# Two transformer layers: windowed and latent attention, product-key experts, gated FFN

A Trainium2 kernel in Tile, and a series of changes to it. Each change is traced through the code, then its result is given.

The kernel keeps the 512 tokens as four blocks of 128 partitions and runs two layers: the first pairs window and latent attention with a product-key expert layer, the second pairs attention and pooling with a gated feed-forward part. `Stream` loads weights into a ring of `wr` tiles and splits each into a high and a low part, and `mm3` multiplies the parts in three matmuls that accumulate in PSUM. The first layer's modulation values are columns of `mod`: the first 16 come from a loop over `k`, and the others from the generator `ada_rest`, which is advanced while attention runs. The expert layer picks keys in `level1` and `level2`, then handles token block 0 by indirect row loads in `gather` and the other three blocks densely through `u_side`, `weigh` and `v_side`. Recorded tile accesses order the engines, and a tile whose tag has no free slot waits until an earlier tile of that tag is released.

## The inputs

The reference program's inputs, by name, type and shape:

~~~text
x: float32 [1, 512, 1024]
c: float32 [1, 1024]
w_ada: float32 [1, 1024, 6144]
b_ada: float32 [1, 6144]
w_in: float32 [1, 1024, 1184]
swa_sink: float32 [1, 8]
mla_q_norm: float32 [1, 256]
w_mla_q_up: float32 [1, 256, 768]
mla_kv_norm: float32 [1, 128]
w_mla_kv_up: float32 [1, 128, 1024]
out_norm_swa: float32 [1, 512]
out_norm_mla: float32 [1, 512]
w_out: float32 [1, 1024, 1024]
w_peer_query: float32 [1, 1024, 2048]
peer_sub_keys: float32 [1, 8, 2, 128, 128]
peer_expert_u: float32 [1, 16384, 1024]
peer_expert_v: float32 [1, 16384, 1024]
final_norm: float32 [1024]
norm1_g_2: float32 [1, 1024]
w_in_2: float32 [1, 1024, 1280]
q_norm_g_2: float32 [1, 64]
k_norm_g_2: float32 [1, 64]
pool_w_2: float32 [1, 4, 128, 128]
pool_b_2: float32 [1, 4, 128]
pool_scale_2: float32 [1, 512]
w_out_2: float32 [1, 1024, 1024]
norm2_g_2: float32 [1, 1024]
w_gate_2: float32 [1, 1024, 2816]
w_up_2: float32 [1, 1024, 2816]
w_down_2: float32 [1, 2816, 1024]
~~~

## The kernel

This version passes the check below. Parts that the changes do not touch are left out, as marked.

~~~python
from contextlib import ExitStack
import numpy as np
import concourse.bass as bass
import concourse.tile as tile
from concourse import mybir
from concourse._compat import with_exitstack
FT = mybir.dt.float32
FR = mybir.dt.float32r
F16 = mybir.dt.float16
BF = mybir.dt.bfloat16
I32 = mybir.dt.int32
U32 = mybir.dt.uint32
AF = mybir.ActivationFunctionType
OP = mybir.AluOpType
AX = mybir.AxisListType
PSUM = bass.MemoryType.PSUM
P = 128
S = 512
D = 1024
NB = S // P
KD = D // P
EPS = 1e-6
NEG = -1e30
LOWEST = -3.0e38
FF = 2816
NF = FF // P
THETA = 10000.0
TD = S - P
CH = (44, 42, 42)
RING = 65
GS = 8
GU = 16
GSCALE = 4096.0
WR, WH, SD = 4, 5, 2
RB = 1
ACT_OJ = 3
SH_BUILD, SH_EARLY, SH_MID, SH_LATE = 1.0, 1.0, 3.0, 3.0
V_BADA = 0
V_QN = 48
V_KVN = 50
V_ON = 51
V_N1 = 59
V_QG = 67
V_KG = 68
V_PB = 69
V_PS = 73
V_N2 = 77
V_SINK = 85
NVEC = 93
C_ID, C_RS, C_RM, C_RA, C_BD, C_MASK = 0, 128, 256, 384, 512, 640
NCONST = 640 + 384
class Stream:
    def __init__(self, nc, pool):
        self.nc, self.pool, self.items, self.out, self.raw = nc, pool, [], {}, {}
        self.d = self.s = 0
    def add(self, key, src, dest=None, lo=None):
        self.items.append((key, src, dest, lo))
    def _load(self):
        key, src, _, _ = self.items[self.d]
        n = src.shape[1]
        raw = self.pool.tile([P, 512], FT, name=f"wr{self.d}", tag="wr", bufs=WR)
        self.nc.sync.dma_start(raw[:, :n], src)
        self.raw[self.d] = raw[:, :n]
        self.d += 1
    def _split(self):
# ... lines 66 to 71 left out
        if dest is None:
            hi = self.pool.tile([P, 512], FR, name=f"wh{i}", tag="wh", bufs=WH)[:, :n]
            lo = self.pool.tile([P, 512], FR, name=f"wl{i}", tag="wl", bufs=WH)[:, :n]
        else:
            hi, lo = dest()
        self.nc.scalar.activation(hi, raw, AF.Copy)
        (lo_eng or self.nc.vector).tensor_tensor(lo, raw, hi.bitcast(FT), op=OP.subtract)
        self.out[key] = (hi, lo)
        self.s += 1
    def fill(self):
        while self.d < min(self.s + WR, len(self.items)):
            self._load()
    def upto(self, key, ahead=SD):
        i = next(n for n, it in enumerate(self.items) if it[0] == key)
        while self.s <= min(i + ahead, len(self.items) - 1):
            if self.items[self.s][2] is not None and self.s > i:
                break
            self._split()
        self.fill()
    def get(self, key, ahead=SD):
        self.upto(key, ahead)
        return self.out.pop(key)
@with_exitstack
def body(ctx, tc, a):
    nc = tc.nc
    V, A, G, T = nc.vector, nc.scalar, nc.gpsimd, nc.tensor
    def pool(st, name, bufs=1, side="left", **kw):
        return st.enter_context(tc.tile_pool(name=name, bufs=bufs, side=side, reuse_waits="tile", **kw))
    def psum(st, name, bufs=8):
        return pool(st, name, bufs, space=PSUM)
    keep = pool(ctx, "keep")
    small = pool(ctx, "small", 4)
    wst = pool(ctx, "wst")
    xd = nc.dram_tensor("x_mid", (S, D), FT, kind="Internal").ap()
    vec = keep.tile([P, NVEC], FT, name="vec")
    con = keep.tile([P, NCONST - 384], FT, name="con")
    ident = con[:, C_ID:C_ID + P]
    mod = keep.tile([P, 48], FT, name="mod")
    ones = keep.tile([P, 1], FT, name="ones")
    V.memset(ones, 1.0)
    ws = Stream(nc, wst)
    def rstd(ss, n, inv, nm):
        t = small.tile([P, n], FT, name=f"rs_t{nm}", tag=f"rs_t{n}")
        V.tensor_scalar(t, ss, inv, EPS, op0=OP.mult, op1=OP.add)
        return rsqrt(t, n, nm)
    def rsqrt(t, n, nm):
        r = small.tile([P, n], FT, name=f"rs_r{nm}", tag=f"rs_r{n}")
        u = small.tile([P, n], FT, name=f"rs_u{nm}", tag=f"rs_u{n}")
        V.tensor_scalar(u.bitcast(I32), t.bitcast(I32), 1, None, op0=OP.arith_shift_right)
        V.tensor_scalar(r.bitcast(I32), u.bitcast(I32), -1.0, float(0x5F3759DF), op0=OP.mult, op1=OP.add)
        for _ in range(3):
            V.tensor_mul(u, r, r)
            V.scalar_tensor_tensor(u, u, -0.5, t, op0=OP.mult, op1=OP.mult)
            V.scalar_tensor_tensor(r, u, 1.5, r, op0=OP.add, op1=OP.mult)
        return r
    def mm3(out, lh, ll, rh, rl, start, stop):
        T.matmul(out, lh, rh, start=start, stop=False)
        T.matmul(out, lh, rl, start=False, stop=False)
        T.matmul(out, ll, rh, start=False, stop=stop)
    def lin(pt, w, kt, o, xh, xl):
        for k in range(kt):
            wh, wl = w[k // 4]
            c = slice(k % 4 * P, (k % 4 + 1) * P)
            mm3(pt[:, o], wh[:, c], wl[:, c], xh(k), xl(k), k == 0, k == kt - 1)
    ALL = slice(0, S)
    def mod_row(ps, tag, row, c0, nm):
        for k0 in range(0, KD, 2):
            pt = ps.tile([P, 2 * P], FT, name=f"{nm}{k0}", tag=tag)
            for k in range(k0, k0 + 2):
                T.matmul(pt[:, (k - k0) * P:(k - k0 + 1) * P],
                         mod[:, c0 + k:c0 + k + 1].to_broadcast([P, P]), ident, start=True, stop=True)
            A.activation(row[:, k0 * P:(k0 + 2) * P], pt, AF.Copy)
    def transposed(pl, ps, xn, dst, gain, bias, nm, lo_eng=None, tag="ps"):
        for k0 in range(0, KD, 4):
            pt = ps.tile([P, 4, P], FT, name=f"{nm}pt{k0}", tag=tag)
            for k in range(4):
                T.transpose(pt[:, k], xn[:, (k0 + k) * P:(k0 + k + 1) * P], ident)
            t = pl.tile([P, 4, P], FT, name=f"{nm}t{k0}", tag="nt", bufs=2)
            for k in range(4):
                if bias is None:
                    V.tensor_scalar(t[:, k], pt[:, k], gain(k0 + k), None, op0=OP.mult)
                elif k % 2:
                    A.activation(t[:, k], pt[:, k], AF.Identity, scale=gain(k0 + k), bias=bias(k0 + k))
                else:
                    V.tensor_scalar(t[:, k], pt[:, k], gain(k0 + k), bias(k0 + k), op0=OP.mult, op1=OP.add)
            h, l = dst(k0)
            A.activation(h, t, AF.Copy)
            (lo_eng or V).tensor_tensor(l, t, h.bitcast(FT), op=OP.subtract)
    def attend(pl, ps, qf, kf, vf, pairs, scale, nm, done, mask=None, sink=None):
        units = [(j, b, e) for j in range(len(pairs)) for b in range(NB) for e in range(2)]
        st = {}
        def keys(b):
            return (max(b - 1, 0), min(b + 2, NB)) if mask is not None else (0, NB)
        def scores(u):
            j, b, e = units[u]
            h = pairs[j][e]
            k0, k1 = keys(b)
            n = (k1 - k0) * P
            sc = ps.tile([P, 512], FT, name=f"{nm}sc{u}", tag="sc", bufs=4)
# ... lines 171 to 180 left out
        def soft_max(u):
            s = st[u]
            h = pairs[units[u][0]][units[u][2]]
            mx = small.tile([P, 1], FT, name=f"{nm}mx{u}", tag="mx")
            V.tensor_reduce(mx, s["sc"][:, :s["n"]], axis=AX.X, op=OP.max)
            s["nm"] = small.tile([P, 1], FT, name=f"{nm}nm{u}", tag="nm")
            if sink is None:
                V.tensor_scalar(s["nm"], mx, -scale, None, op0=OP.mult)
            else:
                V.tensor_scalar(mx, mx, scale, sink[:, h:h + 1], op0=OP.mult, op1=OP.max)
                V.tensor_scalar(s["nm"], mx, -1.0, None, op0=OP.mult)
        def soft_exp(u):
            s = st[u]
            h = pairs[units[u][0]][units[u][2]]
            s["p"] = pl.tile([P, 512], FT, name=f"{nm}p{u}", tag="pp", bufs=5)
            s["rs"] = small.tile([P, 2], FT, name=f"{nm}rs{u}", tag="rs", bufs=6)
            A.activation(s["p"][:, :s["n"]], s["sc"][:, :s["n"]], AF.Exp, bias=s["nm"], scale=scale,
                         accum_out=s["rs"][:, 0:1])
            if sink is not None:
                A.activation(s["rs"][:, 1:2], sink[:, h:h + 1], AF.Exp, bias=s["nm"])
        def soft_norm(u):
            s = st[u]
            if sink is not None:
                V.tensor_add(s["rs"][:, 0:1], s["rs"][:, 0:1], s["rs"][:, 1:2])
            V.reciprocal(s["rs"][:, 0:1], s["rs"][:, 0:1])
            G.tensor_scalar(s["p"][:, :s["n"]], s["p"][:, :s["n"]], s["rs"][:, 0:1], 0.0, op0=OP.mult, op1=OP.add)
        def flip(u):
            s = st[u]
            s["pt"] = ps.tile([P, 512], FT, name=f"{nm}pt{u}", tag="pt", bufs=2)
            for c in range(0, s["n"], P):
                T.transpose(s["pt"][:, c:c + P], s["p"][:, c:c + P], ident)
        def evac(u):
            s = st[u]
            s["pT"] = pl.tile([P, 512], FT, name=f"{nm}pT{u}", tag="pT", bufs=4)
            if u % 3 == 0:
                V.tensor_copy(s["pT"][:, :s["n"]], s["pt"][:, :s["n"]])
            else:
                A.activation(s["pT"][:, :s["n"]], s["pt"][:, :s["n"]], AF.Copy)
        po = {}
        def values(u):
            j, b, _ = units[u]
            if b == 0:
                po[j] = ps.tile([P, S], FT, name=f"{nm}po{j}", tag="po", bufs=2)
            k0, k1 = keys(b)
            for kt in range(k0, k1):
                for e in range(2):
                    T.matmul(po[j][e * 64:(e + 1) * 64, b * P:(b + 1) * P], vf(kt, pairs[j][e]),
                             st[u + e]["pT"][:, (kt - k0) * P:(kt - k0 + 1) * P], start=kt == k0, stop=kt == k1 - 1)
            if b == NB - 1:
                done(j, po.pop(j))
            del st[u], st[u + 1]
        n = len(units)
        for u in range(-3, n + 2):
            if u + 3 < n:
# ... lines 235 to 247 left out
            yield
    def run(*gens):
        for g in gens:
            for _ in g:
                pass
    def rope(pl, ps, raw, rot, cos, sin, nm, rows=slice(0, P), tag="ps"):
        pr = ps.tile([P, S], FT, name=f"{nm}pr", tag=tag)
        T.matmul(pr, con[:, rot:rot + P], raw, start=True, stop=True)
        t = pl.tile([P, S], FT, name=f"{nm}rt", tag="rt", bufs=RB)
        u = pl.tile([P, S], FT, name=f"{nm}ru", tag="ru", bufs=RB)
        G.tensor_tensor(u[rows], raw[rows], cos[rows], op=OP.mult)
        V.tensor_mul(t[rows], pr[rows], sin[rows])
        V.tensor_add(t[rows], t[rows], u[rows])
        return t
# ... lines 262 to 273 left out
    def add_rows(key, src, ks):
        for k in ks:
            for n in range(2):
                cl = slice(n * 512, (n + 1) * 512)
                ws.add((key, k, n), src[k * P:(k + 1) * P, cl],
                       dest=lambda k=k, cl=cl: (wo[key, k][0][:, cl], wo[key, k][1][:, cl]))
    def rows_tiles(pl, key, ks):
        for k in ks:
            wo[key, k] = [pl.tile([P, D], FR, name=f"{key}{k}{c}") for c in "hl"]
    def take_rows(key, k):
        for n in range(2):
            ws.get((key, k, n), 0)
# ... lines 286 to 289 left out
    AHEAD = RING - CH[0]
    def add_u(b):
        for c in range(2):
            ws.add(("u", b, c), a["uT"][b][:, c * 512:(c + 1) * 512])
# ... lines 294 to 313 left out
    x = pool(rx, "x", side="right").tile([P, NB, D], FT, name="x")
    rm = ExitStack()
    mixT = pool(rm, "mixT", side="right").tile([P, 2, KD, S], FR, name="mixT")
# ... lines 317 to 321 left out
    cs = pa.tile([P, D], FT, name="cs")
    nc.scalar.dma_start(cs, a["c"].to_broadcast([P, D]))
    for b in range(NB):
        nc.sync.dma_start(x[:, b], a["x"][b * P:(b + 1) * P, :])
    nc.scalar.dma_start(vec, a["vecs"])
    nc.scalar.dma_start(con, a["consts"][:, :NCONST - 384])
    A.activation(cs, cs, AF.Silu)
    tabs = pq.tile([P, 2, S], FT, name="tabs")
    tabm = pa.tile([P, 3, S], FT, name="tabm")
    maskf = pq.tile([P, 384], FT, name="maskf")
# ... lines 332 to 334 left out
    maskb = pq.tile([P, 384], BF, name="maskb")
    identb = pq.tile([P, P], BF, name="identb")
    qs = pq.tile([P, 2, 4, S], FR, name="qs")
    ks = pq.tile([P, 2, S], FR, name="ks")
    va = pa.tile([P, NB, P], FT, name="va")
    def ada_dma(pl, m, eng, bufs):
        wa = pl.tile([P, D], FT, name=f"wa{m}", tag="wa", bufs=bufs)
        eng.dma_start(wa, a["w_adaT"][m * P:(m + 1) * P, :])
        return wa
    with ExitStack() as s1:
# ... lines 345 to 349 left out
        qa23["t"] = p0.tile([P, 2, KD, 256], FR, name="qa23")
        xnT = p0.tile([P, KD, S], FT, name="xnT")
        ss = small.tile([P, NB], FT, name="ss1", tag="ss4")
        for b in range(NB):
            sq = p0.tile([P, D], BF, name=f"sq1{b}", tag="xn", bufs=1)
# ... lines 355 to 357 left out
        for b in range(NB):
            xn = p0.tile([P, D], FT, name=f"xn{b}", tag="xn", bufs=1)
            V.tensor_scalar(xn, x[:, b], r1[:, b:b + 1], None, op0=OP.mult)
            for k0 in range(0, KD, 4):
                pt = ps.tile([P, 4, P], FT, name=f"xpt{b}_{k0}", tag="ps")
# ... lines 363 to 366 left out
        acc = [ps.tile([P, 512], FT, name=f"acc1{i}", tag="ps") for i in range(8)]
        for k in range(KD):
# ... lines 369 to 371 left out
            for m in (k, k + 8):
                w = was.pop(m)
                V.scalar_tensor_tensor(w, w, 1.0, cs, op0=OP.mult, op1=OP.mult, accum_out=mod[:, m:m + 1])
            V.tensor_add(mod[:, k:k + 9:8], mod[:, k:k + 9:8], vec[:, V_BADA + k:V_BADA + k + 9:8])
            V.tensor_scalar(mod[:, k + 8:k + 9], mod[:, k + 8:k + 9], 1.0, None, op0=OP.add)
            t = p0.tile([P, S], FT, name=f"h1{k}", tag="ht", bufs=2)
            V.tensor_scalar(t, xnT[:, k], mod[:, k + 8:k + 9], mod[:, k:k + 1], op0=OP.mult, op1=OP.add)
            A.activation(hT[:, k], t, AF.Copy)
            G.tensor_tensor(hl[:, k], t, hT[:, k].bitcast(FT), op=OP.subtract)
            w0 = ws.get(("in", k, 0), 1)
            w1 = ws.get(("in", k, 1), 1)
# ... lines 383 to 391 left out
        def raw_copy(pt, nm):
            raw = pb.tile([P, S], FT, name=nm, tag="raw", bufs=3)
            A.activation(raw, pt, AF.Copy)
            return raw
        def q_split(t, hi, lo, rows=slice(0, P)):
            A.activation(hi, t[rows], AF.Copy)
            G.tensor_tensor(lo, t[rows], hi.bitcast(FT), op=OP.subtract)
        raw_kr = raw_copy(acc[4], "rawkr")
        raw_ka = raw_copy(acc[5], "rawka")
        qa = {}
        for i in (2, 3):
            qa[i] = ps.tile([P, S], FT, name=f"qa{i}", tag="ps")
# ... lines 404 to 406 left out
            if i == 2:
                lss = small.tile([P, 2, NB], FT, name="lss", tag="lss")
                lj = pb.tile([P, 256], BF, name="lj", tag="lj", bufs=1)
# ... lines 410 to 412 left out
                lt = small.tile([P, 2, NB], FT, name="lt", tag="lt")
# ... lines 414 to 416 left out
                lat = p1.tile([P, NB, 384], FT, name="lat")
# ... lines 418 to 421 left out
        lT = p1.tile([P, 2, 3, S], FR, name="lT")
        for f in (2, 0, 1):
            pt = ps.tile([P, S], FT, name=f"lpt{f}", tag="ps")
            for b in range(NB):
                T.transpose(pt[:, b * P:(b + 1) * P], lat[:, b, f * P:(f + 1) * P], ident)
            g = vec[:, V_QN + f:V_QN + f + 1]
            A.activation(lT[:, 0, f], pt, AF.Copy, scale=g)
            V.scalar_tensor_tensor(lT[:, 1, f], pt, g, lT[:, 0, f].bitcast(FT), op0=OP.mult, op1=OP.subtract)
        s0.close()
        qm = pool(rp, "qm", side="right").tile([P, 8, S], FT, name="qm")
        vm = pool(rp, "vm", side="right").tile([P, NB, 512], FT, name="vm")
        pada = pool(rp, "pada", side="right")
        km = pool(rp, "km", side="right").tile([P, 8, S], FT, name="km")
        t = rope(pb, ps, raw_ka, C_RS, tabs[:, 0], tabs[:, 1], "ka")
        q_split(t, ks[:, 0], ks[:, 1])
        raws = {0: raw_copy(acc[6], "rawq0")}
        for i in range(4):
            if i < 3:
                raws[i + 1] = raw_copy(acc[7] if i == 0 else qa[i + 1], f"rawq{i + 1}")
            t = rope(pb, ps, raws[i], C_RS, tabs[:, 0], tabs[:, 1], f"q{i}")
            q_split(t, qs[:, 0, i], qs[:, 1, i])
            if i == 0:
                t = rope(pb, ps, raw_kr, C_RM, tabm[:, 1], tabm[:, 2], "kr", rows=slice(64, P))
                for h in range(8):
                    V.tensor_copy(km[64:, h], t[64:])
        for h in range(8):
            if h % 2 == 0:
                w = ws.get(("qup", h // 2))
            pt = ps.tile([P, S], FT, name=f"qu{h}", tag="ps")
            c = slice(h % 2 * 256, h % 2 * 256 + 256)
            lin(pt, [(w[0][:, c], w[1][:, c])], 2, ALL, lambda k: lT[:, 0, k], lambda k: lT[:, 1, k])
            V.tensor_mul(qm[:, h], pt, tabm[:, 0])
        for h in range(8):
            if h % 4 == 0:
                w = ws.get(("kup", h // 4))
            pt = ps.tile([P, S], FT, name=f"kup{h}", tag="ps")
            c = slice(h % 4 * P, (h % 4 + 1) * P)
            mm3(pt, w[0][:, c], w[1][:, c], lT[:, 0, 2], lT[:, 1, 2], True, True)
            A.activation(km[:64, h], pt[:64], AF.Copy)
        w = ws.get(("vup",))
        for b in range(NB):
            pt = ps.tile([P, 512], FT, name=f"vup{b}", tag="ps")
# ... lines 464 to 471 left out
    sums = small.tile([P, 2, NB], FT, name="sums", tag="sums")
    def attn_done(half, pc1):
        sq = pc1.tile([P, 4, S], FT, name=f"osq{half}", tag="osq")
        def done(j, po):
            f = 4 * half + j
            g = vec[:, V_ON + f:V_ON + f + 1]
            A.activation(mixT[:, 0, f], po, AF.Copy, scale=g)
            V.scalar_tensor_tensor(mixT[:, 1, f], po, g, mixT[:, 0, f].bitcast(FT), op0=OP.mult, op1=OP.subtract)
            A.activation(sq[:, j], po, AF.Square)
            if j == 3:
                pt = ps.tile([P, NB], FT, name=f"oss{half}", tag="po", bufs=2)
                for b in range(NB):
                    for i in range(4):
                        T.matmul(pt[:, b:b + 1], sq[:, i, b * P:(b + 1) * P], ones, start=i == 0, stop=i == 3)
                V.tensor_copy(sums[:, half], pt)
        return done
    def ada_rest(pl, ms, nm, bufs=2):
        prev = None
        if bufs == 1:
            for m in ms:
                w = ada_dma(pl, m, nc.gpsimd, 1)
                yield
                G.tensor_tensor(w, w, cs, op=OP.mult)
                yield
                A.activation(w, w, AF.Copy, accum_out=mod[:, m:m + 1])
                yield
            return
        for m in list(ms) + [None]:
            if m is not None:
                w = ada_dma(pl, m, nc.gpsimd, bufs)
                yield
            if prev is not None:
                G.tensor_tensor(prev[1], prev[1], cs, op=OP.mult)
                yield
                A.activation(prev[1], prev[1], AF.Copy, accum_out=mod[:, prev[0]:prev[0] + 1])
            if m is not None:
                prev = (m, w)
            yield
    def zip_run(main, side, every=1):
        n = 0
        for _ in main:
            n += 1
            if n % every == 0:
                next(side, None)
    ada = ada_rest(pada, range(16, 48), "a")
    zip_run(attend(pc, ps, lambda h: (qs[(h // 4) * 64:(h // 4) * 64 + 64, 0, h % 4],
                                      qs[(h // 4) * 64:(h // 4) * 64 + 64, 1, h % 4]),
                   lambda h: (ks[(h // 4) * 64:(h // 4) * 64 + 64, 0], ks[(h // 4) * 64:(h // 4) * 64 + 64, 1]),
                   lambda kt, h: va[:, kt, (h // 4) * 64:(h // 4) * 64 + 64],
                   [(j, j + 4) for j in range(4)], 64 ** -0.5, "sw", attn_done(0, pc1),
                   mask=(identb, maskb), sink=vec[:, V_SINK:V_SINK + 8]), ada)
    fa.close()
    rq.close()
# ... lines 525 to 529 left out
    def wo_loads():
        for k in range(4):
            for n in range(2):
                for _ in range(3):
                    yield
                ws.get(("wo", k, n), 0)
    wol = wo_loads()
    def both():
        while True:
            next(wol, None)
            next(ada, None)
            yield
    zip_run(attend(pc, ps, lambda h: (qm[:, h], None), lambda h: (km[:, h], None),
                   lambda kt, h: vm[:, kt, h * 64:(h + 1) * 64],
                   [(2 * j, 2 * j + 1) for j in range(4)], 96 ** -0.5, "ml", attn_done(1, pc1)), both())
    run(wol, ada)
    V.tensor_add(mod[:, 16:48], mod[:, 16:48], vec[:, V_BADA + 16:V_BADA + 48])
    V.tensor_scalar(mod[:, 32:40], mod[:, 32:40], 1.0, None, op0=OP.add)
    orr = rstd(sums.rearrange("p a b -> p (a b)"), 8, 1.0 / 512, "orr")
    fa.close()
    pps.close()
    rp.close()
# ... lines 552 to 555 left out
    ga = pd1.tile([P, D], FT, name="ga")
    mod_row(ps, "ps", ga, 16, "ga")
    rows_tiles(pd1, "wo", range(4, 8))
    for half in range(2):
        for b in range(NB):
# ... lines 561 to 563 left out
            for n in range(2):
                cl = slice(n * 512, (n + 1) * 512)
                pt = ps.tile([P, 512], FT, name=f"wo{half}{b}{n}", tag="ps")
# ... lines 567 to 570 left out
                t = pd.tile([P, 512], FT, name=f"wot{half}{b}{n}", tag="wot")
# ... lines 572 to 582 left out
    hD = pk.tile([P, 2, KD, TD], FR, name="hD")
    hn = pk.tile([P, D], FT, name="hn")
    gw0 = pk.tile([P, P], FT, name="gw0")
    idx = pk.tile([P, P], I32, name="idx")
    iT = pk.tile([P, 2, TD], F16, name="iT")
    iTn = pk.tile([P, TD], FT, name="iTn")
    gp = pk.tile([P, TD, 2], F16, name="gp")
    ioth = pk.tile([P, P], F16, name="ioth")
# ... lines 591 to 594 left out
    iotf = p1.tile([P, P], FT, name="iotf")
    G.iota(iotf, pattern=[[1, P]], base=0, channel_multiplier=0, allow_small_or_imprecise_dtypes=True)
    V.tensor_copy(ioth, iotf)
    h0 = p1.tile([P, 2, KD, P], FR, name="h0")
    gw = p1.tile([P, NB, P], FT, name="gw")
    ix = p1.tile([P, 2, NB, P], FT, name="ix")
    with ExitStack() as s2:
        pn = pool(s2, "pn", 2)
        for b in range(NB):
            sq = pn.tile([P, D], BF, name=f"sq2{b}", tag="sq", bufs=1)
            ss = small.tile([P, 1], FT, name=f"ss2{b}", tag="nss")
            A.activation(sq, x[:, b], AF.Square, accum_out=ss)
            r = rstd(ss, 1, 1.0 / D, f"n2{b}")
            xn = pn.tile([P, D], FT, name=f"xn2{b}", tag="xn")
            V.tensor_scalar(xn, x[:, b], r, None, op0=OP.mult)
            def dst(k0, b=b):
                if b == 0:
                    return h0[:, 0, k0:k0 + 4], h0[:, 1, k0:k0 + 4]
                c = slice((b - 1) * P, b * P)
                return hD[:, 0, k0:k0 + 4, c], hD[:, 1, k0:k0 + 4, c]
            transposed(pn, ps, xn, dst, lambda k: mod[:, 32 + k:33 + k], lambda k: mod[:, 24 + k:25 + k], f"n2{b}", G)
        ws.upto(("qy", 0, 1), 0)
        for k0 in range(0, KD, 4):
            pt = ps.tile([P, 4, P], FT, name=f"hn{k0}", tag="ps")
            t = pn.tile([P, 4, P], FT, name=f"hs{k0}", tag="hs")
# ... lines 620 to 625 left out
    ring = pool(rg, "ring", side="right").tile([P, RING, TD], FT, name="ring")
    qps = {}
    def query(m):
        w = [ws.get(("qy", m, c)) for c in range(2)]
        qps[m] = ps.tile([P, S], FT, name=f"qp{m}", tag="ps")
        lin(qps[m], w, KD, slice(0, P), lambda k: h0[:, 0, k], lambda k: h0[:, 1, k])
        lin(qps[m], w, KD, slice(P, S), lambda k: hD[:, 0, k], lambda k: hD[:, 1, k])
    def level1(m, top, tif):
        q = m % 2
        qy = pb.tile([P, S], FT, name=f"qy{m}", tag="qy")
# ... lines 636 to 638 left out
        sk = pb.tile([P, P], FT, name=f"sk{m}", tag="sk")
        nc.scalar.dma_start(sk, a["subT"][:, m * P:(m + 1) * P])
        p2 = ps.tile([P, NB, P], FT, name=f"sco{m}", tag="ps")
        for b in range(NB):
            T.matmul(p2[:, b], qy[:, b * P:(b + 1) * P], sk, start=True, stop=True)
        sc = pb.tile([P, NB, P], FT, name=f"scs{m}", tag="scs", bufs=2)
        A.activation(sc, p2, AF.Copy)
        ti = pb.tile([P, NB, 16], U32, name=f"tpi{m}", tag="tpi")
# ... lines 647 to 653 left out
    def level2(h, top, tif):
        cand = pb.tile([P, NB, 80], FT, name=f"cand{h}", tag="cand")
# ... lines 656 to 660 left out
        best = pb.tile([P, NB, 16], FT, name=f"best{h}", tag="best")
        pos = pb.tile([P, NB, 16], U32, name=f"pos{h}", tag="pos")
# ... lines 663 to 669 left out
        pf = pb.tile(sh, FT, name=f"pf{h}", tag="pf")
        V.tensor_copy(pf, pos)
        t1 = pb.tile(sh, FT, name=f"t1{h}", tag="t1")
        V.tensor_scalar(t1, pf, 8.0, 0.0, op0=OP.subtract, op1=OP.max)
        ti = pb.tile(sh, I32, name=f"ti{h}", tag="ti")
        V.tensor_copy(ti, t1)
        V.tensor_scalar(ti, ti, 3, None, op0=OP.arith_shift_right)
        a1 = pb.tile(sh, FT, name=f"a1{h}", tag="a1")
# ... lines 678 to 680 left out
        V.scalar_tensor_tensor(t1, a1, -8.0, t1, op0=OP.mult, op1=OP.add)
        V.tensor_scalar(pf, pf, 72.0, 0.0, op0=OP.subtract, op1=OP.max)
        V.tensor_add(a1, a1, pf)
        V.tensor_sub(t1, t1, pf)
        hs = slice(h * 16, (h + 1) * 16)
        ge = pb.tile(sh, FT, name=f"ge{h}", tag="ge")
        V.tensor_tensor(ge, best, best[:, :, 0:1].to_broadcast(sh), op=OP.subtract)
        A.activation(ge, ge, AF.Exp)
        for q, w in ((0, a1), (1, t1)):
            for k0, n in ((0, 8), (8, 16)):
                flush(2)
                eq = pb.tile([P, NB, 8, n], FT, name=f"eq{h}_{q}_{k0}", tag="eq", bufs=3)
                V.tensor_tensor(eq, w[:, :, k0:k0 + 8, None].to_broadcast([P, NB, 8, n]),
                                iotf[:, None, None, 0:n].to_broadcast([P, NB, 8, n]), op=OP.is_equal)
                G.tensor_tensor(eq, eq, tif[:, :, q, None, 0:n].to_broadcast([P, NB, 8, n]), op=OP.mult)
                eqs.append((ix[:, q, :, h * 16 + k0:h * 16 + k0 + 8], eq))
        gs = pb.tile([P, NB], FT, name=f"gs{h}", tag="gs")
        V.tensor_reduce(gs, ge, axis=AX.X, op=OP.add)
        V.reciprocal(gs, gs)
        V.tensor_tensor(gw[:, :, hs], ge, gs[:, :, None].to_broadcast(sh), op=OP.mult)
    eqs = []
    def flush(n=0):
        while len(eqs) > n:
            o, e = eqs.pop(0)
            V.tensor_reduce(o, e, axis=AX.X, op=OP.add)
    query(0)
    for h in range(8):
        top = pb.tile([P, NB, 2, 16], FT, name=f"top{h}", tag="top")
        tif = pb.tile([P, NB, 2, 16], FT, name=f"tif{h}", tag="tif")
        level1(2 * h, top, tif)
        flush()
        level1(2 * h + 1, top, tif)
        level2(h, top, tif)
    flush()
    V.scalar_tensor_tensor(idx, ix[:, 0, 0], 128.0, ix[:, 1, 0], op0=OP.mult, op1=OP.add)
    V.tensor_copy(gw0, gw[:, 0])
    for q in (1, 0, 2):
        pt = ps.tile([P, 512], FT, name=f"ixT{q}", tag="ps")
        for b in range(1, NB):
            T.transpose(pt[:, (b - 1) * P:b * P], ix[:, q, b] if q < 2 else gw[:, b], ident)
# ... lines 721 to 724 left out
        else:
            gt = pb.tile([P, TD], FT, name="gt", tag="qy")
            A.activation(gt, pt[:, :TD], AF.Copy, scale=GSCALE)
            V.tensor_copy(gp[:, :, 1], gt)
            V.tensor_tensor(gp[:, :, 0], gt, gp[:, :, 1], op=OP.subtract)
    s1.close()
    gp32 = gp.rearrange("p t c -> p (t c)").bitcast(FT)
# ... lines 732 to 736 left out
    act = pac.tile([P, P], FT, name="act")
    acc = pac.tile([P, D], FT, name="acc")
    vac = [ps.tile([P, 512], FT, name=f"vac{i}") for i in range(6)]
    starts = [sum(CH[:c]) for c in range(3)]
    def gate_hot(c, g, on_act):
        n, i0 = CH[c], starts[c]
        tt = slice(g * GS, (g + 1) * GS)
        oj = pg.tile([P, GS, P], F16, name=f"oj{c}_{g}", tag="oj", bufs=3)
# ... lines 745 to 751 left out
        oi = pg.tile([P, GS, 44], F16, name=f"oi{c}_{g}", tag="oi", bufs=1)
        V.tensor_tensor(oi[:, :, :n], iT[:, 0, tt, None].to_broadcast([P, GS, n]),
                        ioth[:, None, i0:i0 + n].to_broadcast([P, GS, n]), op=OP.is_equal)
        og = pg.tile([P, GS, 44], FT, name=f"og{c}_{g}", tag="og", bufs=3)
        V.tensor_tensor(og[:, :, :n], oi[:, :, :n], gp32[:, tt, None].to_broadcast([P, GS, n]), op=OP.mult)
        return c, g, oj, og
    def gate_sum(c, g, oj, og):
        n, i0 = CH[c], starts[c]
        tt = slice(g * GS, (g + 1) * GS)
        pt = ps.tile([P, GS, 44], FT, name=f"pG{c}_{g}", tag="pG")
# ... lines 762 to 771 left out
    def gate_group(c, g, on_act, lag=2):
        hot.append(gate_hot(c, g, on_act))
        if len(hot) > lag:
            gate_sum(*hot.pop(0))
    gact = {}
    def u_side(b):
        w = [ws.get(("u", b, c)) for c in range(2)]
        pa_ = ps.tile([P, TD], FT, name=f"pA{b}", tag="pA")
        lin(pa_, w, KD, slice(0, TD), lambda k: hD[:, 0, k], lambda k: hD[:, 1, k])
        gact[b] = ring[:, CH[0] + b] if b < AHEAD else pg.tile([P, TD], FT, name=f"ga{b}", tag="ga")
        A.activation(gact[b], pa_, AF.Gelu)
    def weigh(b):
        w = pg.tile([P, TD], FT, name=f"w{b}", tag="w", bufs=1)
        V.tensor_mul(w, gact.pop(b), ring[:, b % RING])
        wh = pg.tile([P, TD], FR, name=f"wwh{b}", tag="wwh")
        A.activation(wh, w, AF.Copy)
        wl = pg.tile([P, TD], FR, name=f"wwl{b}", tag="wwl")
        last["w"] = V.tensor_tensor(wl, w, wh.bitcast(FT), op=OP.subtract).ins
        return wh, wl
    last = {}
    def v_side(b, wh, wl):
        v = [ws.get(("v", b, n)) for n in range(2)]
        for t in range(3):
            sl = slice(t * P, (t + 1) * P)
            for n in range(2):
                mm3(vac[2 * t + n], wh[:, sl], wl[:, sl], v[n][0], v[n][1], b == 0, b == P - 1)
    units = []
    for j0 in range(0, P, GU):
        for i in range(GU):
            units.append(("u", j0 + i))
            if j0:
                units.append(("v", j0 - GU + i))
    units += [("v", j) for j in range(P - GU, P)]
    def gather(kind, j):
        r = pr.tile([P, D], FT, name=f"{kind}r{j}", tag="row")
        G.indirect_dma_start(out=r, out_offset=None, in_=a[kind],
                             in_offset=bass.IndirectOffsetOnAxis(ap=idx[:, j:j + 1], axis=0))
        if kind == "u":
            V.scalar_tensor_tensor(r, r, 1.0, hn, op0=OP.mult, op1=OP.mult, accum_out=act[:, j:j + 1])
            if j % GU == GU - 1:
                js = slice(j - GU + 1, j + 1)
                A.activation(act[:, js], act[:, js], AF.Gelu)
                V.tensor_mul(act[:, js], act[:, js], gw0[:, js])
        elif j == 0:
            V.tensor_scalar(acc, r, act[:, 0:1], None, op0=OP.mult)
        else:
            V.scalar_tensor_tensor(acc, r, act[:, j:j + 1], acc, op0=OP.mult, op1=OP.add)
    NG = TD // GS
# ... lines 820 to 829 left out
    share = [SH_BUILD if b in build else (SH_EARLY if b < AHEAD else (SH_MID if b < 64 else SH_LATE)) for b in range(P)]
    scale = len(units) / sum(share)
    due, done = 0.0, 0
    wts = weigh(0)
    for b in range(P):
# ... lines 835 to 843 left out
        v_side(b, *wts)
        if b + 1 < P:
            wts = weigh(b + 1)
        due += share[b] * scale
        while done < min(len(units), round(due)):
            with tc.issue_after(last["w"]):
                gather(*units[done])
            done += 1
    while done < len(units):
        gather(*units[done])
        done += 1
    rg.close()
    rx = ExitStack()
    x = pool(rx, "x2", side="right").tile([P, NB, D], FT, name="x2")
    rm = ExitStack()
    mixT = pool(rm, "mixT2", side="right").tile([P, 2, KD, S], FR, name="mixT2")
# ... lines 860 to 862 left out
    gf = pf.tile([P, D], FT, name="gf")
# ... lines 864 to 866 left out
    fg = pf.tile([P, D], FT, name="fg")
    nc.scalar.dma_start(fg, a["final_norm"].to_broadcast([P, D]))
    for b in range(NB):
# ... lines 870 to 872 left out
        else:
            for n in range(2):
                cl = slice(n * 512, (n + 1) * 512)
                t = pf.tile([P, 512], FT, name=f"pt{b}_{n}", tag="pt", bufs=2)
                V.scalar_tensor_tensor(t, vac[2 * (b - 1) + n], 1.0 / GSCALE, gf[:, cl], op0=OP.mult, op1=OP.mult)
                V.tensor_add(x[:, b, cl], x[:, b, cl], t)
        ss = small.tile([P, 2], FT, name=f"fss{b}", tag="fss")
        sq = pf.tile([P, D], BF, name=f"fsq{b}", tag="fsq")
# ... lines 881 to 884 left out
        s2 = small.tile([P, 2], FT, name=f"fs2{b}", tag="fs2")
        V.scalar_tensor_tensor(s2[:, 0:1], ss[:, 1:2], r, r, op0=OP.mult, op1=OP.mult)
        q = rstd(s2[:, 0:1], 1, 1.0 / D, f"g{b}")
        V.tensor_mul(s2[:, 1:2], q, r)
        xn = pf.tile([P, D], FT, name=f"xn3{b}", tag="xn", bufs=2)
        V.tensor_scalar(xn, x[:, b], s2[:, 1:2], None, op0=OP.mult)
        G.tensor_scalar(x[:, b], x[:, b], r, 0.0, op0=OP.mult, op1=OP.add)
        bl = slice(b * P, (b + 1) * P)
        transposed(pf, ps, xn, lambda k0: (hT[:, k0:k0 + 4, bl], hl[:, k0:k0 + 4, bl]),
                   lambda k: vec[:, V_N1 + k:V_N1 + k + 1], None, f"n3{b}", G, tag="pA" if b % 2 else "pG")
    sp.close()
    s1.close()
# ... lines 897 to 899 left out
    tabs = pa.tile([P, 6, S], FT, name="tabs2")
    nc.scalar.dma_start(tabs, a["tabs"].rearrange("n p s -> p n s")[:, 5:11])
    pw = pa.tile([P, 4, P], FT, name="pw")
    nc.scalar.dma_start(pw, a["pool_w"].rearrange("g c d -> c g d"))
    qs = pa.tile([P, 2, 4, S], FR, name="qs2")
    ks = pa.tile([P, 2, S], FR, name="ks2")
    vn = pa.tile([P, NB, P], FT, name="vn2")
    mix2 = pa.tile([P, 2, KD, S], FR, name="mix2")
    with ExitStack() as s1:
        pb = pool(s1, "qb", 2)
        ps = psum(s1, "psq")
        def proj(ms):
            w = {m: [ws.get(("w2", m, c), 1 if len(ms) > 1 else SD) for c in range(2)] for m in ms}
            pt = {m: ps.tile([P, S], FT, name=f"w2p{m}", tag="ps") for m in ms}
            for o in ((slice(0, 256), slice(256, S)) if len(ms) > 1 else (ALL,)):
                for m in ms:
                    lin(pt[m], w[m], KD, o, lambda k: hT[:, k, o], lambda k: hl[:, k, o])
            return pt
        def qk_a(pt, gain, nm):
            raw = pb.tile([P, S], FT, name=f"{nm}raw", tag="qraw", bufs=3)
            V.tensor_copy(raw, pt)
            sq = pb.tile([P, S], FT, name=f"{nm}sq", tag="qsq")
            A.activation(sq, pt, AF.Square)
            return raw, sq
        def qk_b(raw, sq, gain, nm):
            pn = ps.tile([P, NB, 2], FT, name=f"{nm}pn", tag="ps")
            for b in range(NB):
                T.matmul(pn[:, b], sq[:, b * P:(b + 1) * P], con[:, C_BD:C_BD + P:64], start=True, stop=True)
            ss = small.tile([P, NB, 2], FT, name=f"{nm}ss", tag="qss")
            V.tensor_copy(ss, pn)
            return rstd(ss.rearrange("p b h -> p (b h)"), 8, 1.0 / 64, nm)
        def qk_c(raw, r, gain, nm):
            pb2 = ps.tile([P, NB, P], FT, name=f"{nm}pb", tag="ps")
            for b in range(NB):
                for j in range(2):
                    T.matmul(pb2[j * 64:(j + 1) * 64, b],
                             r[:, 2 * b + j:2 * b + j + 1].to_broadcast([P, 64]), ident, start=True, stop=True)
            V.scalar_tensor_tensor(raw, raw, gain, pb2.rearrange("p b t -> p (b t)"), op0=OP.mult, op1=OP.mult)
        def qk_d(raw, hi, lo, nm):
            t = rope(pb, ps, raw, C_RA, tabs[:, 0], tabs[:, 1], nm)
            A.activation(hi, t, AF.Copy)
            G.tensor_tensor(lo, t, hi.bitcast(FT), op=OP.subtract)
        def pool_a(g, pt):
            w = (2, 4, 8, 16)[g]
            pad = pb.tile([P, S + 16], FT, name=f"pad{g}", tag="pad")
# ... lines 945 to 948 left out
            while step < w:
                nx = pb.tile([P, S + 16], FT, name=f"win{g}_{step}", tag="win")
                V.tensor_tensor(nx[:, :n - step], cur[:, :n - step], cur[:, step:n], op=OP.add)
                cur, n, step = nx, n - step, step * 2
            av = pb.tile([P, S], FT, name=f"av{g}", tag="av")
# ... lines 954 to 956 left out
        def pool_b(g, av):
            py = ps.tile([P, S], FT, name=f"py{g}", tag="ps")
            T.matmul(py, pw[:, g], av, start=True, stop=True)
            V.tensor_scalar(av, py, vec[:, V_PB + g:V_PB + g + 1], vec[:, V_PS + g:V_PS + g + 1],
                            op0=OP.add, op1=OP.mult)
            A.activation(mix2[:, 0, 4 + g], av, AF.Copy)
            G.tensor_tensor(mix2[:, 1, 4 + g], av, mix2[:, 0, 4 + g].bitcast(FT), op=OP.subtract)
        kg, qg = vec[:, V_KG:V_KG + 1], vec[:, V_QG:V_QG + 1]
        todo = []
        def chain(pt, gain, hi, lo, nm):
            raw, sq = qk_a(pt, gain, nm)
            yield
            r = qk_b(raw, sq, gain, nm)
            yield
            qk_c(raw, r, gain, nm)
            yield
            qk_d(raw, hi, lo, nm)
        def vchain(pt):
            vt = pb.tile([P, S], FT, name="vt2", tag="vt", bufs=1)
            A.activation(vt, pt, AF.Copy)
            yield
            pv = ps.tile([P, 512], FT, name="pv2", tag="ps")
            for b in range(NB):
                T.transpose(pv[:, b * P:(b + 1) * P], vt[:, b * P:(b + 1) * P], ident)
            A.activation(vn, pv, AF.Copy)
        def pchain(g, pt):
            av = pool_a(g, pt)
            yield
            pool_b(g, av)
        def step():
            for g in list(todo):
                if next(g, 1) == 1:
                    todo.remove(g)
        pt = proj((4, 5))
# ... lines 991 to 1005 left out
    def done2(j, po):
        A.activation(mix2[:, 0, j], po, AF.Copy)
        V.tensor_tensor(mix2[:, 1, j], po, mix2[:, 0, j].bitcast(FT), op=OP.subtract)
    def w4_loads():
        for k in (4, 5, 6, 7):
            for n in range(2):
                for _ in range(3):
                    yield
                ws.get(("w4", k, n), 0)
    side = w4_loads()
    zip_run(attend(pc, ps, lambda h: (qs[(h // 4) * 64:(h // 4) * 64 + 64, 0, h % 4],
# ... lines 1017 to 1019 left out
                   [(j, j + 4) for j in range(4)], 64 ** -0.5, "at", done2), side)
    run(side)
    rm.close()
    s1 = ExitStack()
# ... lines 1024 to 1026 left out
    for half in (1, 0):
        if half == 0:
            pass
        for b in range(NB):
# ... lines 1031 to 1033 left out
            for n in range(2):
                cl = slice(n * 512, (n + 1) * 512)
                pt = ps.tile([P, 512], FT, name=f"w4{half}{b}{n}", tag="sc", bufs=4)
# ... lines 1037 to 1047 left out
    hq = p1.tile([P, 2, KD, S], FR, name="hq")
    hT, hl = hq[:, 0], hq[:, 1]
    fh = p1.tile([P, 2, NF, S], FR, name="fh")
    with ExitStack() as s2:
        ps = psum(s2, "psu")
        for b in range(NB):
            sq = pb.tile([P, D], BF, name=f"sq4{b}", tag="sq", bufs=1)
            ss = small.tile([P, 1], FT, name=f"ss4{b}", tag="nss")
            A.activation(sq, x[:, b], AF.Square, accum_out=ss)
            r = rstd(ss, 1, 1.0 / D, f"n4{b}")
            xn = pb.tile([P, D], FT, name=f"xn4{b}", tag="xn")
            V.tensor_scalar(xn, x[:, b], r, None, op0=OP.mult)
            bl = slice(b * P, (b + 1) * P)
            transposed(pb, ps, xn, lambda k0: (hT[:, k0:k0 + 4, bl], hl[:, k0:k0 + 4, bl]),
                       lambda k: vec[:, V_N2 + k:V_N2 + k + 1], None, f"n4{b}", G)
        def ffn_act(m, pg_, pu):
            sg = pb.tile([P, S], FT, name=f"sg{m}", tag="sg")
            A.activation(sg, pg_, AF.Silu)
            V.tensor_mul(sg, sg, pu)
            A.activation(fh[:, 0, m], sg, AF.Copy)
            V.tensor_tensor(fh[:, 1, m], sg, fh[:, 0, m].bitcast(FT), op=OP.subtract)
        prev = None
        for m in range(NF):
            keys = ("gate", "up")
            if m == 0:
                w = {c: [ws.get((c, m, i), 0) for i in range(2)] for c in keys}
                pt = {c: ps.tile([P, S], FT, name=f"{c}p{m}", tag="ps") for c in keys}
# ... lines 1075 to 1077 left out
            else:
                pt = {}
                for c in keys:
                    w = [ws.get((c, m, i)) for i in range(2)]
                    pt[c] = ps.tile([P, S], FT, name=f"{c}p{m}", tag="ps")
# ... lines 1083 to 1088 left out
    for n in range(2):
        cl = slice(n * 512, (n + 1) * 512)
        pd = [ps.tile([P, 512], FT, name=f"pd{n}_{b}", tag=f"pd{b}") for b in range(NB)]
        for k in range(NF):
            wh, wl = ws.get(("down", n, k))
            for b in range(NB):
                sl = slice(b * P, (b + 1) * P)
                mm3(pd[b], fh[:, 0, k, sl], fh[:, 1, k, sl], wh, wl, k == 0, k == NF - 1)
        for b in range(NB):
            V.tensor_add(x[:, b, cl], x[:, b, cl], pd[b])
# ... lines 1099 to 1101 left out
def _constants():
# ... lines 1103 to 1118 left out
    def table(dim):
        inv = (f(1.0) / (f(THETA) ** (np.arange(0, dim, 2, dtype=f) / f(dim)))).astype(f)
        ang = np.arange(S, dtype=f)[:, None] * inv[None, :]
        return np.cos(ang).T.astype(f), np.sin(ang).T.astype(f)
    tab = np.zeros((11, P, S), f)
    c, s = table(64)
    tab[0] = np.tile(c, (4, 1))
    tab[1] = np.tile(s, (4, 1))
    c, s = table(32)
    tab[2, :64] = 1.0
    tab[2, 64:96] = np.tile(c, (2, 1))
    tab[2, 96:112] = -s
    tab[2, 112:] = s
    tab[3, 64:] = np.tile(c, (4, 1))
    tab[4, 64:] = np.tile(s, (4, 1))
# ... lines 1134 to 1145 left out
def _pack(w):
    k, m = w.shape
    return np.ascontiguousarray(w.reshape(k // P, P, m // P, P).transpose(2, 1, 0, 3)).reshape(m // P, P, k)
def _rows(w):
    return np.ascontiguousarray(w.transpose(1, 0, 2)).reshape(P, -1)
def _cols(v):
    return np.ascontiguousarray(v.reshape(-1, P).T)
def _layout(inp):
# ... lines 1154 to 1169 left out
    vecs = np.concatenate([
        _cols(i["b_ada"][0]), _cols(i["mla_q_norm"][0]), _cols(i["mla_kv_norm"][0]),
        _cols(i["out_norm_swa"][0][order]), _cols(i["out_norm_mla"][0]), _cols(i["norm1_g_2"][0]),
        np.tile(i["q_norm_g_2"][0], 2)[:, None], np.tile(i["k_norm_g_2"][0], 2)[:, None],
# ... lines 1174 to 1187 left out
def kernel(**inputs):
# ... lines 1189 to 1192 left out
    for name, v in _layout(inputs).items():
        v = np.ascontiguousarray(v)
        arrays[f"in_{name}_dram"] = v
        args[name] = nc.dram_tensor(f"in_{name}_dram", v.shape, mybir.dt.from_np(v.dtype), kind="ExternalInput").ap()
    args["out"] = nc.dram_tensor("out_0_dram", (S, D), FT, kind="ExternalOutput").ap()
    with tile.TileContext(nc) as tc:
        body(tc, args)
    r = _run(nc, [arrays], core_ids=[0])
    return r.results[0]["out_0_dram"].reshape(1, S, D)
~~~

## The check

Each version is built for the chip and then run in the instruction-level simulator with its race detector on. The run must end, and the outputs must be finite and agree with the reference within bounds. A version can fail by a data race (a PSUM bank conflict among them), a semaphore race, a deadlock, NaN or inf, wrong values, a read of memory that it has not written, or a refusal by the build. The simulator fills memory that was never written with NaN and refuses most reads of bytes that still belong to an earlier tile. Tile gives a tile its slot at its first write; tiles of one tag take their slots in the order in which the code first writes them, while other ready work may be reordered; a deadlock over slots is found when the kernel is built.

## Change 1, to the kernel above

~~~diff
--- before.py
+++ after.py
@@ -203,7 +203,7 @@
             if sink is not None:
                 V.tensor_add(s["rs"][:, 0:1], s["rs"][:, 0:1], s["rs"][:, 1:2])
             V.reciprocal(s["rs"][:, 0:1], s["rs"][:, 0:1])
-            G.tensor_scalar(s["p"][:, :s["n"]], s["p"][:, :s["n"]], s["rs"][:, 0:1], 0.0, op0=OP.mult, op1=OP.add)
+            G.tensor_scalar(s["p"][:, :s["n"]], s["p"][:, :s["n"]], s["rs"][:, 0:1], None, op0=OP.mult)
         def flip(u):
             s = st[u]
             s["pt"] = ps.tile([P, 512], FT, name=f"{nm}pt{u}", tag="pt", bufs=2)
@@ -443,7 +443,7 @@
             if i == 0:
                 t = rope(pb, ps, raw_kr, C_RM, tabm[:, 1], tabm[:, 2], "kr", rows=slice(64, P))
                 for h in range(8):
-                    V.tensor_copy(km[64:, h], t[64:])
+                    G.tensor_copy(km[64:, h], t[64:])
         for h in range(8):
             if h % 2 == 0:
                 w = ws.get(("qup", h // 2))
@@ -688,11 +688,11 @@
         A.activation(ge, ge, AF.Exp)
         for q, w in ((0, a1), (1, t1)):
             for k0, n in ((0, 8), (8, 16)):
-                flush(2)
                 eq = pb.tile([P, NB, 8, n], FT, name=f"eq{h}_{q}_{k0}", tag="eq", bufs=3)
                 V.tensor_tensor(eq, w[:, :, k0:k0 + 8, None].to_broadcast([P, NB, 8, n]),
                                 iotf[:, None, None, 0:n].to_broadcast([P, NB, 8, n]), op=OP.is_equal)
                 G.tensor_tensor(eq, eq, tif[:, :, q, None, 0:n].to_broadcast([P, NB, 8, n]), op=OP.mult)
+                flush(2)
                 eqs.append((ix[:, q, :, h * 16 + k0:h * 16 + k0 + 8], eq))
         gs = pb.tile([P, NB], FT, name=f"gs{h}", tag="gs")
         V.tensor_reduce(gs, ge, axis=AX.X, op=OP.add)
@@ -786,9 +786,8 @@
         wh = pg.tile([P, TD], FR, name=f"wwh{b}", tag="wwh")
         A.activation(wh, w, AF.Copy)
         wl = pg.tile([P, TD], FR, name=f"wwl{b}", tag="wwl")
-        last["w"] = V.tensor_tensor(wl, w, wh.bitcast(FT), op=OP.subtract).ins
+        V.tensor_tensor(wl, w, wh.bitcast(FT), op=OP.subtract)
         return wh, wl
-    last = {}
     def v_side(b, wh, wl):
         v = [ws.get(("v", b, n)) for n in range(2)]
         for t in range(3):
@@ -846,8 +845,7 @@
             wts = weigh(b + 1)
         due += share[b] * scale
         while done < min(len(units), round(due)):
-            with tc.issue_after(last["w"]):
-                gather(*units[done])
+            gather(*units[done])
             done += 1
     while done < len(units):
         gather(*units[done])
@@ -888,7 +886,7 @@
         V.tensor_mul(s2[:, 1:2], q, r)
         xn = pf.tile([P, D], FT, name=f"xn3{b}", tag="xn", bufs=2)
         V.tensor_scalar(xn, x[:, b], s2[:, 1:2], None, op0=OP.mult)
-        G.tensor_scalar(x[:, b], x[:, b], r, 0.0, op0=OP.mult, op1=OP.add)
+        G.tensor_scalar(x[:, b], x[:, b], r, None, op0=OP.mult)
         bl = slice(b * P, (b + 1) * P)
         transposed(pf, ps, xn, lambda k0: (hT[:, k0:k0 + 4, bl], hl[:, k0:k0 + 4, bl]),
                    lambda k: vec[:, V_N1 + k:V_N1 + k + 1], None, f"n3{b}", G, tag="pA" if b % 2 else "pG")
~~~

The change drops the `0.0` add from two `G.tensor_scalar` calls, moves the `km[64:, h]` copies to GpSimd, moves `flush(2)` below the two `eq` operations, and removes `tc.issue_after` around `gather`. Two things are to be checked: whether each new `eq` can get one of its three slots while earlier entries of `eqs` await reduction, and whether `gather` keeps its dependences on `row`, `act` and `acc` without `tc.issue_after`.

`level2` makes four `eq` tiles per head on a tag with `bufs=3`, and `eqs` is empty when it starts, because `flush()` stands between the two `level1` calls. With `flush(2)` below the multiply, the fourth `eq` is first written while `eqs` holds three entries, and the reduction of the first stands after that write. That `V.tensor_reduce` reads the first `eq` and writes its slice of `ix`; it uses nothing of the fourth. Being ready after the first multiply, it can be ordered ahead of the waiting write, and it frees the slot.

`gather` is still called in the order of `units`. Each `row` goes from `G.indirect_dma_start` to one Vector reader, the 16 columns of `act[:, js]` are finished in a unit before the "v" units that read them, and every `acc` update after the first reads the previous one. Those tile accesses carry the waits.

`G.tensor_copy(km[64:, h], t[64:])` stays in SBUF, since `t` shares its pool with `u`, which GpSimd already writes. Dropping the addition of 0.0 keeps the products.

Verdict: it passes the check.

Result: the version passed the check.

## Change 2, to the kernel above

~~~diff
--- before.py
+++ after.py
@@ -688,7 +688,6 @@
         A.activation(ge, ge, AF.Exp)
         for q, w in ((0, a1), (1, t1)):
             for k0, n in ((0, 8), (8, 16)):
-                flush(2)
                 eq = pb.tile([P, NB, 8, n], FT, name=f"eq{h}_{q}_{k0}", tag="eq", bufs=3)
                 V.tensor_tensor(eq, w[:, :, k0:k0 + 8, None].to_broadcast([P, NB, 8, n]),
                                 iotf[:, None, None, 0:n].to_broadcast([P, NB, 8, n]), op=OP.is_equal)
~~~

The change removes the `flush(2)` call at the head of the inner loop of `level2`, so pending entries of `eqs` are reduced only by the `flush()` calls outside it. Two things are to be checked: whether the fourth `eq` of a head can get one of the three slots of its tag, and whether every slice of `ix` is reduced from its own `eq` before `idx` and the transposes read it.

The loops over `q` and `k0` make four `eq` tiles per head, and the tag has `bufs=3`. Now `eqs` grows to four entries, and their reductions stand in `flush()` after the next head's `level1(2 * h, top, tif)`, or after the loop for `h` = 7. Each reduction reads one `eq` and writes one slice of `ix`; the first three take nothing from that `level1` or from the fourth `eq`. The body is recorded whole before it is ordered, so the first reduction is ready once its own `G.tensor_tensor` is done. It can go ahead of the fourth tile's waiting first write and free a slot, and no circle forms.

`eqs.append((ix[:, q, :, h * 16 + k0:h * 16 + k0 + 8], eq))` stores each tile with its own destination, and `eqs.pop(0)` keeps the pair together. Eight heads give 32 entries of 8 columns, which are all 128 columns for both values of `q`, over all four blocks. The last `flush()` stands before `V.scalar_tensor_tensor(idx, ix[:, 0, 0]` and the transposes of `ix`, which therefore depend on these writes.

Verdict: it passes the check.

Result: the version passed the check.

## Change 3, to the kernel above

~~~diff
--- before.py
+++ after.py
@@ -846,8 +846,7 @@
             wts = weigh(b + 1)
         due += share[b] * scale
         while done < min(len(units), round(due)):
-            with tc.issue_after(last["w"]):
-                gather(*units[done])
+            gather(*units[done])
             done += 1
     while done < len(units):
         gather(*units[done])
@@ -888,7 +887,7 @@
         V.tensor_mul(s2[:, 1:2], q, r)
         xn = pf.tile([P, D], FT, name=f"xn3{b}", tag="xn", bufs=2)
         V.tensor_scalar(xn, x[:, b], s2[:, 1:2], None, op0=OP.mult)
-        G.tensor_scalar(x[:, b], x[:, b], r, 0.0, op0=OP.mult, op1=OP.add)
+        G.tensor_scalar(x[:, b], x[:, b], r, None, op0=OP.mult)
         bl = slice(b * P, (b + 1) * P)
         transposed(pf, ps, xn, lambda k0: (hT[:, k0:k0 + 4, bl], hl[:, k0:k0 + 4, bl]),
                    lambda k: vec[:, V_N1 + k:V_N1 + k + 1], None, f"n3{b}", G, tag="pA" if b % 2 else "pG")
~~~

The change calls `gather` in the main loop without `tc.issue_after(last["w"])`, and drops the `0.0` add from the `G.tensor_scalar` that scales `x[:, b]` by `r`. Two things are to be checked: whether the `row` slots and the accesses to `act` and `acc` stay correctly ordered without that edge, and whether the single-operation `G.tensor_scalar` builds and leaves the same values in `x[:, b]`.

`gather` takes one `row` tile per unit, and `G.indirect_dma_start` is its first writer. One Vector instruction then reads it: a "u" unit needs `hn` and writes `act[:, j:j + 1]`, while a "v" unit needs `act` and, after the first, the previous `acc`. Row tiles are first written in the order of `units`, and every "v" of a group of 16 stands after the "u" unit that applies Gelu and `gw0` to `act[:, js]`. The oldest row still held thus waits for no later unit, so it is read and released. The write to `r`, the in-place steps on `act` and the chain through `acc` are tile accesses that carry their own waits; the removed block put none of them in place.

`V.tensor_scalar(xn, x[:, b], s2[:, 1:2], None, op0=OP.mult)` on the line above already has the one-operation form. It reads `x[:, b]` before GpSimd overwrites it, and that write waits for the read. The product with `r` was formerly followed by adding 0.0, which leaves its value, and `x` lies in SBUF, which GpSimd reaches.

Verdict: it passes the check.

Result: the version passed the check.

## Change 4, to the kernel above

~~~diff
--- before.py
+++ after.py
@@ -513,7 +513,7 @@
             n += 1
             if n % every == 0:
                 next(side, None)
-    ada = ada_rest(pada, range(16, 48), "a")
+    ada = ada_rest(pada, range(16, 40), "a")
     zip_run(attend(pc, ps, lambda h: (qs[(h // 4) * 64:(h // 4) * 64 + 64, 0, h % 4],
                                       qs[(h // 4) * 64:(h // 4) * 64 + 64, 1, h % 4]),
                    lambda h: (ks[(h // 4) * 64:(h // 4) * 64 + 64, 0], ks[(h // 4) * 64:(h // 4) * 64 + 64, 1]),
~~~

The change shortens the column range given to `ada_rest` from 16 to 47 to 16 to 39, leaving the later `V.tensor_add` over `mod[:, 16:48]` as it is. Two things are to be checked: whether every column of `mod[:, 16:48]` has been written before that `V.tensor_add` reads it, and whether `mod[:, 40:48]` holds the modulation values that its later readers need.

`ada_rest` writes one column of `mod` per value of `m`, by `accum_out=mod[:, prev[0]:prev[0] + 1]`. With `range(16, 40)` the generator handles 24 values, and the trailing `None` pass flushes the last one, column 39. `run(wol, ada)` drains it, so columns 16 to 39 are written by then; the loop over `k` before attention wrote columns 0 to 15. The next line, `V.tensor_add(mod[:, 16:48], mod[:, 16:48], vec[:, V_BADA + 16:V_BADA + 48])`, reads 32 columns. Columns 40 to 47, 32 bytes in each of 128 partitions, are read there with no product stored in them. The addition depends on earlier writers of `mod`, yet waiting for all of them cannot fill those eight columns.

For the second place, the same instruction writes its sum back over `mod[:, 40:48]`. The sums of `w_adaT` blocks 40 to 47 times `cs` are not in it, so a chip would leave stale bytes plus bias there. The simulator refuses the read at the addition, before any later reader of these columns.

Verdict: it reads memory that it has not written, or goes out of bounds.

Result: the version read memory that it had not written, or went out of bounds.

~~~text
RuntimeError: Attempt to read data for sbuf tensor mod_66 (id: 8) accessed memory that's partially uninitialized
~~~
